# A change to a kernel

A Trainium2 kernel in raw Bass. Each change is traced through the code before it is run; then its result is given, and at the end why.

## The inputs

From the reference program:

~~~python
D_MODEL = 1024
BATCH = 1
SEQ = 128
DEPTH = 2
DEC_BATCH = 1
DEC_SEQ = 512
PAST_LEN = 128
GRID_W = 64
N_EVEN = (DEPTH + 1) // 2
N_ODD = DEPTH // 2
EPS = 1e-6
Q_BLOCK = 128
ROPE_BASE = 10000.0
B_HEADS = 8
B_KV_HEADS = 2
B_HEAD_DIM = 64
A_HEADS = 4
A_QK_DIM = 64
A_V_DIM = 128
A_CHUNK = 64
EVEN_IN = B_HEADS * B_HEAD_DIM + 2 * B_KV_HEADS * B_HEAD_DIM + A_HEADS * (2 * A_QK_DIM + 2 * A_V_DIM) + 4 * A_HEADS
EVEN_MIX = B_HEADS * B_HEAD_DIM + A_HEADS * A_V_DIM
C_HEADS = 8
C_Q_LORA = 384
C_KV_LORA = 256
C_NOPE = 64
C_ROPE = 32
C_V = 64
D_RNN = 512
RG_BLOCKS = 8
RG_BW = D_RNN // RG_BLOCKS
RG_C = 8.0
CONV_W = 4
CONV_LEFT = 2
ODD_IN = C_Q_LORA + C_KV_LORA + C_ROPE + 2 * D_RNN
ODD_MIX = C_HEADS * C_V + D_RNN
N_EXPERTS = 16
EXPERT_FF = 512
EC_CAPACITY = 2
kernel_name = 'hybrid_diffusion_prefix_step'
~~~

The reference program's inputs, by name, type and shape:

~~~text
x_prompt: float32 [1, 128, 1024]
x_sample: float32 [1, 512, 1024]
state_mlstm_C: float32 [1, 1, 2, 4, 64, 128]
state_mlstm_n: float32 [1, 1, 2, 4, 64]
state_mlstm_m: float32 [1, 1, 2, 4]
cache_gqa_k: float32 [1, 1, 128, 2, 64]
cache_gqa_v: float32 [1, 1, 128, 2, 64]
cache_mla_ckv: float32 [1, 1, 128, 256]
cache_mla_krope: float32 [1, 1, 128, 32]
state_rglru_h: float32 [1, 1, 2, 512]
c: float32 [1, 1024]
c_ctx: float32 [1024]
norm1_w: float32 [2, 1024]
norm2_w: float32 [2, 1024]
final_norm_w: float32 [1024]
ada_w: float32 [2, 1024, 6144]
ada_b: float32 [2, 6144]
ev_w_in: float32 [1, 1024, 2320]
ev_w_out: float32 [1, 1024, 1024]
gqa_q_norm: float32 [1, 64]
gqa_k_norm: float32 [1, 64]
mlstm_gate_b: float32 [1, 16]
mlstm_norm_w: float32 [1, 512]
od_w_in: float32 [1, 1024, 1696]
od_w_out: float32 [1, 1024, 1024]
mla_q_norm: float32 [1, 384]
mla_kv_norm: float32 [1, 256]
mla_w_uq: float32 [1, 384, 768]
mla_w_ukv: float32 [1, 256, 1024]
rg_conv_w: float32 [1, 4, 512]
rg_conv_b: float32 [1, 512]
rg_wa: float32 [1, 2, 8, 64, 64]
rg_ba: float32 [1, 2, 512]
rg_wx: float32 [1, 2, 8, 64, 64]
rg_bx: float32 [1, 2, 512]
rg_lambda: float32 [1, 2, 512]
router_w: float32 [2, 1024, 16]
exp_w_gate: float32 [2, 16, 1024, 512]
exp_w_up: float32 [2, 16, 1024, 512]
exp_w_down: float32 [2, 16, 512, 1024]
~~~

## The kernel

This version passes the check below. Parts that the changes do not touch are left out, as marked.

~~~python
import itertools
import math
from contextlib import ExitStack
import concourse.bass as bass
from concourse import mybir
F32 = mybir.dt.float32
F32R = mybir.dt.float32r
U32 = mybir.dt.uint32
I32 = mybir.dt.int32
BF16 = mybir.dt.bfloat16
ALU = mybir.AluOpType
ACT = mybir.ActivationFunctionType
# ... lines 13 to 68 left out
def build(nc, A, O):
    ctx = ExitStack()
    with ctx:
# ... lines 72 to 102 left out
        def keep_busy(pe, n, b):
            for _ in range(n):
                pe.matmul(bank(b, P), ident[:, :], ident[:, :], start=True, stop=True)
# ... lines 106 to 200 left out
        def front():
# ... lines 202 to 262 left out
            with nc.Block("front") as block:
                @block.sync
                def _(sp):
# ... lines 266 to 301 left out
                    for p, (c, k) in enumerate(pieces):
# ... lines 303 to 332 left out
                def _(pe):
# ... lines 334 to 378 left out
                    def gate(step):
# ... lines 380 to 392 left out
                        else:
                            pe.wait_ge(s["gE"], 3)
                            for kind, src in enumerate((g_a, g_w1, g_en, g_wk)):
# ... lines 396 to 445 left out
                def _(act):
# ... lines 447 to 452 left out
                    def weights_high(i):
                        raw, high = weights[i][0:2]
# ... lines 455 to 457 left out
                        for k in range(0, KD, 2):
                            act.activation(high[:, k:k + 2, :], raw[:, k:k + 2, :], ACT.Copy).then_inc(s["whigh"], 1)
# ... lines 460 to 537 left out
                def _(dve):
# ... lines 539 to 561 left out
                    def weights_low(i):
                        raw, high, low = weights[i][0:3]
                        for k in range(0, KD, 2):
                            dve.wait_ge(s["whigh"], 4 * i + k // 2 + 1)
                            dve.tensor_tensor(low[:, k:k + 2, :], raw[:, k:k + 2, :], high[:, k:k + 2, :], ALU.subtract).then_inc(s["wlow"], 1)
# ... lines 567 to 737 left out
        def mlstm():
# ... lines 739 to 763 left out
            with nc.Block("mlstm") as block:
                @block.gpsimd
                def _(pool):
                    for n, (d, i) in enumerate(steps):
# ... lines 768 to 788 left out
                def _(pe):
# ... lines 790 to 856 left out
                    for i, t in enumerate(order):
# ... lines 858 to 872 left out
                    for n in range(TILES):
                        if n < 2:
                            keep_busy(pe, (8, 6)[n], 3)
                        turn(n)
                    keep_busy(pe, 7, 7)
                @block.scalar
                def _(act):
# ... lines 880 to 903 left out
                    for n, (d, i) in enumerate(steps):
# ... lines 905 to 921 left out
                    for n, t in enumerate(order):
# ... lines 923 to 1021 left out
        def attention(name, heads, scale, q_of, k_of, v_of, slots, tmp, extra=None, short=0):
# ... lines 1023 to 1050 left out
            with nc.Block(name) as block:
# ... lines 1052 to 1056 left out
                def _(pe):
# ... lines 1058 to 1082 left out
                    for i in range(N + NB - 1):
                        if i < N:
# ... lines 1085 to 1091 left out
                            for a in range(2 if wide[i] else 1):
                                w = slice(a * HALF, (a + 1) * HALF) if wide[i] else slice(0, short + P)
                                for n, k in enumerate(parts):
# ... lines 1095 to 1190 left out
        def out_splits(l, s):
            def scalar_end(act):
                act.wait_ge(s["w"], 16)
                for k in SPLIT_FIRST[l]:
                    act.activation(wv_high[:, k, :], wv[:, k, :], ACT.Copy).then_inc(s["high"], 1)
            def vector_end(dve):
                for n, k in enumerate(SPLIT_FIRST[l]):
                    dve.wait_ge(s["high"], n + 1)
# ... lines 1199 to 1223 left out
        PLACE_OF = {w: m for m, w in enumerate(EXPERT_ORDER)}
# ... lines 1225 to 1230 left out
        wraw = [nc.alloc_sbuf_tensor_at(f"wraw{i}", [P, 4096], F32, offset=place[n] + 4 * at) for i, (n, at) in enumerate(SLOT_AT)]
# ... lines 1232 to 1247 left out
        def out_and_route(l, early, ready, following, x_in, final_w=None):
# ... lines 1249 to 1350 left out
            def tensor_choice(pe, selected):
# ... lines 1352 to 1354 left out
                keep_busy(pe, 2, 5)
# ... lines 1356 to 1362 left out
                keep_busy(pe, 5, 5)
# ... lines 1364 to 1413 left out
            then = experts(l, ready, routed, following, x_in, final_w)
            with nc.Block(f"out_{l}") as block:
# ... lines 1416 to 1447 left out
                def _(pe):
# ... lines 1449 to 1485 left out
                    keep_busy(pe, 6, 7)
# ... lines 1487 to 1505 left out
                    keep_busy(pe, 20, 3)
                    turn(PT)
                    keep_busy(pe, 6, 3)
                    pe.wait_ge(s["top"], 1)
                    for n, a in enumerate((idxf[0:NE, 0:CAPS], vals[0:NE, 0:CAPS])):
# ... lines 1511 to 1517 left out
                def _(dve):
# ... lines 1519 to 1556 left out
                    for n, k in enumerate(split_later):
# ... lines 1558 to 1647 left out
        def final_norm(x_in, final_w):
# ... lines 1649 to 1659 left out
            def tensor_last(pe):
                def add_rows(t):
                    pe.wait_ge(x_in[t], 16)
                    for h, b in enumerate(BANKS[t]):
# ... lines 1664 to 1707 left out
            def sync_last(sp):
# ... lines 1709 to 1713 left out
            return {"tensor_last": tensor_last, "scalar_before": scalar_before, "scalar_last": scalar_last, "vector_low": vector_low, "vector_last": vector_last, "sync_last": sync_last}
        def experts(l, ready, routed, following, x_in, final_w=None):
# ... lines 1716 to 1737 left out
            def sync(sp):
# ... lines 1739 to 1743 left out
                if following:
                    following["sync_first"](sp)
# ... lines 1746 to 1748 left out
                if following:
                    following["sync_last"](sp, s["mm"])
# ... lines 1751 to 1757 left out
                if finishing:
                    finishing["sync_last"](sp)
            def gpsimd(pool):
# ... lines 1761 to 1780 left out
                if following:
                    following["gpsimd_last"](pool)
                pool.wait_ge(s["sc"], 16 * (NE - 1))
            def tensor(pe):
# ... lines 1785 to 1803 left out
                def first_hidden():
                    pe.wait_ge(s["selc"], 1)
                    for k in range(4):
                        mm = pe.transpose(bank(k // 2)[:, k % 2 * P:(k % 2 + 1) * P], picked_s[:, k, :], ident[:, :])
                    mm.then_inc(s["xT"], 2)
                    for m in (0, 1):
                        pe.wait_ge(ready[m], landed(m))
                    pairs = [[wraw[m][:, k * 512:(k + 1) * 512] for m in (0, 1)] for k in range(KD)]
                    for n, k in enumerate((0, 4, 1, 5, 2, 6, 3, 7)):
                        if n < 3:
                            pe.wait_ge(s["xk"], n + 1)
                        elif n == 3:
                            pe.wait_ge(s["xca"], 1)
                        elif n == 4:
                            pe.wait_ge(s["xcd"], 1)
                        if n == 2:
                            routed["tensor_chosen"](pe)
                        if n == 5:
                            routed["tensor_prompts"](pe, s["sel"])
                        if n == 7:
                            pe.wait_ge(s["selc"], 2)
                            for j in range(2):
                                mm = pe.transpose(bank(j)[:, 0:P], picked_p[:, j, :], ident[:, :])
                            mm.then_inc(s["xT"], 2)
                        samples(2, xgT[:, 0, k, :], pairs[k], n == 0, n == KD - 1)
                    pe.wait_ge(s["xca"], 2)
                    pe.wait_ge(s["xcd"], 2)
                    for k in range(KD):
                        if k == 4:
                            pe.wait_ge(s["gat1"], 16)
                            turn_rows(1, slice(0, CAPS))
                        mm = prompts(4, xgT[:, 0, k, :], pairs[k], k == 0, k == KD - 1)
                    mm.then_inc(s["mm"], 2)
                def into_hidden(e, h):
                    gate_at, up_at = PLACE_OF[0, e], PLACE_OF[1, e]
                    if h == 0:
                        pe.wait_ge(s["xca"], e + 2)
                        pe.wait_ge(s["xcd"], e + 2)
                        if e >= 2:
                            pe.wait_ge(s["hid"], e)
                        for m in (gate_at, up_at):
                            pe.wait_ge(ready[m % NSLOT], landed(m))
                    for k in range(4 * h, 4 * h + 4):
                        pair = [wraw[m % NSLOT][:, k * 512:(k + 1) * 512] for m in (gate_at, up_at)]
                        samples(5, xgT[:, e % 2, k, :], pair, k == 0, k == KD - 1)
                        mm = prompts(3, xgT[:, e % 2, k, :], pair, k == 0, k == KD - 1)
                    if h:
                        mm.then_inc(s["mm"], 2)
                def turn_hidden(e):
                    pe.wait_ge(s["hid"], e + 1)
                    if e:
                        pe.wait_ge(s["hc"], e)
                    for f in range(FB):
                        mm = pe.transpose(bank(6)[:, f * CAP:(f + 1) * CAP], hid[0:CAP, f::FB], ident[0:CAP, 0:CAP])
                    mm.then_inc(s["hT"], 1)
                def down(e):
                    m = PLACE_OF[2, e]
                    pe.wait_ge(s["hc"], e + 1)
                    if 0 < e < NE - 1:
                        pe.wait_ge(s["ys"], e)
                    pe.wait_ge(ready[m % NSLOT], landed(m))
                    b, bp = down_banks(e)
                    for f in range(FB):
                        pair = [wraw[m % NSLOT][:, f * D + c * 512:f * D + (c + 1) * 512] for c in range(2)]
                        samples(b, hidT[:, f, :], pair, f == 0, f == FB - 1)
                        mm = prompts(bp, hidT[:, f, :], pair, f == 0, f == FB - 1)
                    mm.then_inc(s["mm"], 1)
                routed["tensor_choice"](pe, s["sel"])
                first_hidden()
                for e in range(1, NE):
                    into_hidden(e, 0)
                    turn_hidden(e - 1)
                    if 1 < e < NE - 1:
                        turn(e + 1)
                    into_hidden(e, 1)
                    if e == 1:
                        turn(2)
                    down(e - 1)
                turn_hidden(NE - 1)
                if following:
                    following["tensor_last"](pe)
                down(NE - 1)
# ... lines 1886 to 1892 stand in the diff
                        for c in conds:
                            lo, hi = ((0, CAPS), (CAPS, CAP))[c]
                            ins = act.activation(xgT[:, e % 2, k, lo:hi], bank(0)[:, k * CAP + lo:k * CAP + hi], ACT.Identity,
                                                 scale=scale_of[:, c, k:k + 1], bias=shift_of[:, c, k:k + 1])
                    ins.then_inc(s["xca"], 1)
                def modulate_picked(k):
                    return act.activation(xgT[:, 0, k, 0:CAPS], bank(0)[:, k % 4 * P + k // 4 * CAPS:k % 4 * P + (k // 4 + 1) * CAPS], ACT.Identity,
                                          scale=scale_of[:, 0, k:k + 1], bias=shift_of[:, 0, k:k + 1])
                def modulate_prompts(k):
                    return act.activation(xgT[:, :, k, CAPS:CAP], bank(0)[:, 16 * k:16 * k + 2 * CAPP].rearrange("p (e n) -> p e n", e=2), ACT.Identity,
                                          scale=scale_of[:, 1, k:k + 1], bias=shift_of[:, 1, k:k + 1])
                def turned_rows(e):
                    act.wait_ge(s["xT"], 2 * e + 3)
                    if e >= 2:
                        act.wait_ge(s["mm"], PLACE_OF[1, e - 2] + 1)
                    modulate(e, (0, 1) if e > 1 else (0,))
                def turned_hidden(e):
                    act.wait_ge(s["hT"], e + 1)
                    if e:
                        act.wait_ge(s["mm"], PLACE_OF[2, e - 1] + 1)
                    act.activation(hidT, bank(6)[:, 0:FB * CAP].rearrange("p (k c) -> p k c", k=FB), ACT.Copy).then_inc(s["hc"], 1)
                def gate_hidden(e):
                    act.wait_ge(s["mm"], PLACE_OF[1, e] + 1)
                    if e:
                        act.wait_ge(s["hid"], e)
                    b, bp = hidden_banks(e)
                    act.activation(sg[S2, 0:FF], psum[0:CAPS, b, :], ACT.Silu).then_inc(s["hs"], 1)
                    for q in range(2):
                        act.activation(sg[quad(2 + q, CAPP), FF:FF + QP], psum[quad(q, CAPP), bp, 0:QP], ACT.Silu).then_inc(s["hs"], 1)
                routed["scalar_prompts"](act)
                act.wait_ge(s["sel"], 1)
                act.activation(picked_s, bank(1).rearrange("p (k d) -> p k d", k=4), ACT.Copy).then_inc(s["selc"], 1)
                act.wait_ge(s["xT"], 2)
                for k in (0, 4, 1):
                    modulate_picked(k).then_inc(s["xk"], 1)
                modulate_picked(5).then_inc(s["xca"], 1)
                act.wait_ge(s["sel"], 2)
                act.activation(picked_p, bank(3)[:, 0:256].rearrange("p (k d) -> p k d", k=2), ACT.Copy).then_inc(s["selc"], 1)
                act.wait_ge(s["xT"], 4)
                for k in (0, 2, 4):
                    modulate_prompts(k)
                modulate_prompts(6).then_inc(s["xca"], 1)
                for e in range(NE):
                    if e:
                        turned_hidden(e - 1)
                    if e + 1 < NE:
                        turned_rows(e + 1)
                    gate_hidden(e)
                turned_hidden(NE - 1)
                if finishing:
                    finishing["scalar_before"](act)
                def result_high(c):
                    part = slice(c * 512, (c + 1) * 512)
                    act.wait_ge(s["last"], 3 * (c + 1))
                    act.activation(y_high[0:CAP, part], y_last[0:CAP, part], ACT.Copy).then_inc(s["lasthigh"], 1)
                if following:
                    following["scalar_last"](act, s["mm"], result_high)
                else:
                    for c in range(2):
                        result_high(c)
                    finishing["scalar_last"](act)
            def vector(dve, own):
                def modulate(e, conds):
                    for k in range(4, KD):
                        for c in conds:
                            lo, hi = ((0, CAPS), (CAPS, CAP))[c]
                            at = (k - 4) * CAP
                            ins = dve.tensor_scalar(xgT[:, e % 2, k, lo:hi], bank(1)[:, at + lo:at + hi], scale_of[:, c, k:k + 1], shift_of[:, c, k:k + 1],
                                                    ALU.mult, ALU.add)
                    ins.then_inc(s["xcd"], 1)
                def modulate_picked(k):
                    return dve.tensor_scalar(xgT[:, 0, k, 0:CAPS], bank(1)[:, (k % 4 - 2) * P + k // 4 * CAPS:(k % 4 - 2) * P + (k // 4 + 1) * CAPS], scale_of[:, 0, k:k + 1], shift_of[:, 0, k:k + 1],
                                             ALU.mult, ALU.add)
                def modulate_prompts(k):
                    return dve.tensor_scalar(xgT[:, :, k, CAPS:CAP], bank(1)[:, 16 * (k - 1):16 * (k - 1) + 2 * CAPP].rearrange("p (e n) -> p e n", e=2),
                                             scale_of[:, 1, k:k + 1], shift_of[:, 1, k:k + 1], ALU.mult, ALU.add)
                def turned_rows(e):
                    dve.wait_ge(s["xT"], 2 * e + 4)
                    if e >= 2:
                        dve.wait_ge(s["mm"], PLACE_OF[1, e - 2] + 1)
                    modulate(e, (0, 1) if e > 1 else (0,))
                def hidden(e):
                    if e:
                        dve.wait_ge(s["hT"], e)
                    dve.wait_ge(s["hs"], 3 * e + 1)
                    b, bp = hidden_banks(e)
                    dve.tensor_tensor(hid[0:CAPS, :], sg[S2, 0:FF], psum[S2, b, :], ALU.mult)
                    dve.wait_ge(s["hs"], 3 * e + 3)
                    for q in range(2):
                        ins = dve.tensor_tensor(hid[CAPS:CAP, q * QP:(q + 1) * QP], sg[quad(2 + q, CAPP), FF:FF + QP], psum[quad(2 + q, CAPP), bp, 0:QP], ALU.mult)
                    ins.then_inc(s["hid"], 1)
                def weigh_sample(e, y, c):
                    rows = slice(c * CAPS, (c + 1) * CAPS)
                    return dve.scalar_tensor_tensor(out=y[0:CAPS, c * 512:(c + 1) * 512], in0=psum[rows, down_banks(e)[0], :], scalar=gd[rows, 0, e:e + 1], in1=g2s[rows, :],
                                                    op0=ALU.mult, op1=ALU.mult)
                def weigh_prompt(e, y, q):
                    rows = quad(q, CAPP)
                    return dve.scalar_tensor_tensor(out=y[CAPS:CAP, q * QP:(q + 1) * QP], in0=psum[rows, down_banks(e)[1], 0:QP],
                                                    scalar=gd[rows, 1, e:e + 1], in1=g2p[rows, :], op0=ALU.mult, op1=ALU.mult)
                def weigh(e):
                    dve.wait_ge(s["mm"], PLACE_OF[2, e] + 1)
                    if e:
                        dve.wait_ge(s["sc"], 16 * e)
                    else:
                        dve.wait_ge(s["g2"], 16 * 6)
                        dve.wait_ge(s["gates"], 6)
                    for c in range(2):
                        weigh_sample(e, ye, c)
                    for q in range(4):
                        ins = weigh_prompt(e, ye, q)
                    ins.then_inc(s["ys"], 1)
                routed["vector_choice"](dve, own)
                dve.wait_ge(s["xT"], 2)
                for k in (2, 6, 3):
                    modulate_picked(k)
                modulate_picked(7).then_inc(s["xcd"], 1)
                routed["vector_chosen"](dve)
                dve.wait_ge(s["xT"], 4)
                for k in (1, 3, 5):
                    modulate_prompts(k)
                modulate_prompts(7).then_inc(s["xcd"], 1)
                for c in range(2):
                    dve.tensor_copy(gd[c * CAPS:(c + 1) * CAPS, 0, :], gate[0:CAPS, :]).then_inc(s["gates"], 1)
                for q in range(4):
                    dve.tensor_copy(gd[quad(q, CAPP), 1, :], gate[CAPS:CAP, :]).then_inc(s["gates"], 1)
                for e in range(NE):
                    if e + 1 < NE:
                        turned_rows(e + 1)
                    hidden(e)
                    if e:
                        weigh(e - 1)
                dve.tensor_copy(idf[0:CAP, :], idx[:, NE - 1:NE]).then_inc(s["idf"], 1)
                if following:
                    following["vector_before"](dve)
                dve.wait_ge(s["ids"], 16)
                dve.wait_ge(s["idf"], 1)
                dve.tensor_scalar(pick_last[0:CAP, :], ids[0:CAP, :], idf[0:CAP, :], None, ALU.is_equal)
                dve.wait_ge(s["mm"], M)
                for c in range(2):
                    for q in (2 * c, 2 * c + 1):
                        weigh_prompt(NE - 1, y_last, q).then_inc(s["last"], 1)
                    weigh_sample(NE - 1, y_last, c).then_inc(s["last"], 1)
                for c in range(2):
                    part = slice(c * 512, (c + 1) * 512)
                    dve.wait_ge(s["lasthigh"], c + 1)
                    if finishing:
                        finishing["vector_low"](dve, c)
                    else:
# ... lines 2041 to 2046 stand in the diff
        XL = NT + 7
        XS, XPR = 2, NS + 5
        CW, CP = XPR + NP - XS + 1, XPR - XS
        xp = pc(4, XL)
        xg = pc(4, NT)
        rgbd_at = pc.at
        rgbd = pc(16, P)
        xc = [pc(CW)] + [xp[:, f, 0:CW] for f in range(3)]
        tabs_c, kr_rows = pc(ST, 2, CROPE), pc(CROPE)
        rgbd_low = Carve(proj_r, rgbd_at)(16, P)
        wkv = rgbd.rearrange("p a n -> p (a n)")
        wkn, wvc = (wkv[:, i * 1024:(i + 1) * 1024].rearrange("p (k n) -> p k n", k=2) for i in range(2))
        wuq = Carve(ringf)(3, CH * CQK)
        xmf = xm[:, :, :].rearrange("p a b -> p (a b)")
        modf = modrow[:, :, :].rearrange("p a b -> p (a b)")
        gate_tiles = [(ringf, 8192 + 1280 * n) for n in range(2)] + [(ringf, 2560 + 1280 * n) for n in range(4)] + [(holdf, 0), (xmf, 0)]
        Rt = [x[:, a:a + NT] for x, a in gate_tiles]
        It = [x[:, a + NT:a + 2 * NT] for x, a in gate_tiles]
        th = [holdf[:, 1280:1280 + NT], xmf[:, 1280:1280 + NT]] + [ringf[:, 20736 + NT * n:20736 + NT * (n + 1)] for n in range(6)]
        nq, nkv, tq = ringf[:, 7680:7680 + CQL], modf[:, NT:NT + CKVL], modf[:, 0:NT]
        ck_rows = ringf[:, 12032:12288]
        qT2 = Carve(projf)(CH, NT)
        SLOT_C = [projf[:, 5120 + 2560 * i:7680 + 2560 * i].rearrange("p (j n) -> p j n", j=TILES) for i in range(2)]
        kT2 = Carve(ringf, 10752)(CH, NT + P)
        v2 = [ringf[:, 8192 + 512 * n:8704 + 512 * n] for n in range(TILES)] + [xmf[:, 512:1024]]
        MLA_TOP = 16896
        Qr = Carve(ringf, MLA_TOP)(TILES, CH * CQK)
        xrc = Carve(xr[:, :, :].rearrange("p a b -> p (a b)"))
        cqT, ckvT = xrc(3, NT), xrc(2, NT + P)
        xtc = Carve(xT[:, 0:4, :].rearrange("p a b -> p (a b)"))
        ra, rb = xtc(ST, CH * CROPE), xtc(ST, CH * CROPE)
        ROWS = [("rg_conv_w", 16), ("rg_conv_b", 4), ("rg_ba", 8), ("rg_bx", 8), ("rg_lambda", 8), ("state_rglru_h", 8)]
        NROW = 5 * KD + sum(c for _, c in ROWS)
        row_at = dict(zip([nm for nm, _ in ROWS], itertools.accumulate([5 * KD] + [c for _, c in ROWS])))
        keep = sb("keep", [P, 272])
        prow, par, sp_ = keep[0:NROW, 0:128], keep[:, 128:128 + NROW], keep[:, 224:232]
        e_, z_, z2, p_ = (keep[:, 232 + 8 * i:240 + 8 * i] for i in range(4))
        rgbd_high = [Carve(hold_r, 512 * f)(4, P) for f in range(3)] + [Carve(ring_r, 2048)(4, P)]
        CW2 = CW
        xc_halves = [[ring_r[:, a + CW2 * i:a + CW2 * i + CW] for i in range(2)] for a in (12288, 12288 + 2 * CW2, 12288 + 4 * CW2, 21760)]
        GSPANS = ((0, 3 * P), (3 * P, CW - 3 * P))
        LAT = 416
        PAIRS = tuple((k, k + 2) for k in range(0, KD, 2))
        HALVES = ((0, 5), (5, KD))
        ODD_CUTS = [(ODD_TOK, 512, 4 * 4096, PAIRS, (2 * 4096,)), (0, LAT, 5 * 4096, PAIRS, (3 * 4096,)),
                    (LAT, ODD_TOK - LAT, 0, HALVES, (20480, 23808)), (ODD_TOK + 512, 512, 4 * 4096, PAIRS, (3 * 4096,))]
        def odd_weight(i):
            c, n, raw_at, parts, high_at = ODD_CUTS[i]
            if len(high_at) == 1:
                high = cube(ring_r, high_at[0], n)
                pieces = [high[:, a:b, :] for a, b in parts]
            else:
                pieces = [ring_r[:, at:at + (b - a) * n].rearrange("p (k n) -> p k n", n=n) for (a, b), at in zip(parts, high_at)]
            columns = [x[:, k, :] for x, (a, b) in zip(pieces, parts) for k in range(b - a)]
            return (cube(ringf, raw_at, n), list(zip(parts, pieces)), cube(ring_r, raw_at, n),
                    A["od_w_in"][0, :, c:c + n].rearrange("(k p) n -> p k n", p=P), columns)
        odd_w = [odd_weight(i) for i in range(len(ODD_CUTS))]
        def odd_ahead():
            s = {n: sem("n1a_" + n) for n in ("rows", "turnrows", "par", "own", "whigh", "w0", "w1", "w2")}
            def sync_first(sp):
                for cond in range(2):
                    sp.dma_start(prow[2 * KD * cond:2 * KD * (cond + 1), :], mod_rows[1, cond, 0:2 * D].rearrange("(k p) -> k p", p=P)).then_inc(s["rows"], 16)
                sp.dma_start(prow[4 * KD:5 * KD, :], A["norm1_w"][1].rearrange("(k p) -> k p", p=P)).then_inc(s["rows"], 16)
                for nm, c in ROWS:
                    a = A[nm]
                    names = {3: "a b (f p) -> (a b f) p", 2: "a (f p) -> (a f) p", 4: "a b c (f p) -> (a b c f) p"}[len(a.shape)]
                    sp.dma_start(prow[row_at[nm]:row_at[nm] + c, :], a.rearrange(names, p=P)).then_inc(s["rows"], 16)
            def sync_last(sp, mm):
                for i, used in enumerate((41, 43, 46)):
                    sp.wait_ge(mm, used)
                    sp.dma_start(odd_w[i][0], odd_w[i][3]).then_inc(s[f"w{i}"], 16)
            def tensor_last(pe):
                pe.wait_ge(s["rows"], 16 * 9)
                pe.transpose(bank(7)[:, 0:NROW], prow, ident[0:NROW, 0:NROW]).then_inc(s["turnrows"], 1)
            def scalar_last(act, mm, result_high):
# ... lines 2122 to 2131 stand in the diff
                dve.wait_ge(s["turnrows"], 1)
                dve.tensor_copy(par, bank(7)[:, 0:NROW]).then_inc(s["par"], 1)
                dve.wait_ge(s["par"], 1)
# ... lines 2135 to 2140 stand in the diff
                    dve.tensor_tensor(lo[:, a:b, :], raw[:, a:b, :], high, ALU.subtract)
            def gpsimd_last(pool):
                raw, highs, lo = odd_w[1][0:3]
                for n in (2, 3):
# ... lines 2145 to 2151 stand in the diff
                                             "ssq", "root", "recip", "turned", "tmp", "xhigh", "xlow", "mm", "act", "dve", "own", "aown",
                                             "conv", "chigh", "clow", "ghigh", "glow", "gmm", "sg", "y", "ex", "b", "sqrt", "h", "sum", "gelu", "fin", "cend",
                                             "sq", "root2", "norm", "t", "tc", "qmm", "qc", "q2", "kvmm", "mc", "qt", "qtc", "krd", "out", "outh")}
            ssq, rstd = small[:, 0:TILES], small[:, 8:8 + TILES]
            ssq2, rs2 = small[:, 16:26], small[:, 32:42]
            cend = small[:, 184:192]
            diag = small[:, 320:576].rearrange("p (a c) -> p a c", a=2)
            krot = small[:, 320:320 + 2 * ST * CROPE].rearrange("p (a t d) -> p a t d", a=2, t=ST)
            KR0 = CQL + CKVL
            junk = xg.rearrange("p f n -> p (f n)")[:, 0:D]
            UB = 4
            SEL_BANK = (0, 2, 6, 2, 2)
            SPANS = ((0, NS), (NS, NP))
            XSPANS = ((0, 3 * P), (3 * P, 2 * P))
            PIECES = {3: (0, 2), 4: (2, 4)}
            SPLIT_AT = {0: 0, 2: 4, 3: 4 + len(HALVES)}
            units = [("po0", t, 0) for t in range(ST)]
            units += [("xp", 0, 0), ("xp", 1, 0), ("po0", PT, 0)]
            units += [("xp", f, sp_n) for f, sp_n in ((0, 1), (1, 1), (2, 0), (2, 1), (3, 0), (3, 1))]
            units += [("po1", t, 0) for t in range(TILES)]
            units += [("xg", f, sp_n) for f in range(4) for sp_n in range(2)]
            N = len(units)
            XP_END, PO0_END, PO1_END = 13, 7, 18
            WOF = {"xp": 0, "po0": 1, "po1": 2, "xg": 3}
            by_dve = [1 if what == "po0" else 0 for what, _, _ in units]
            def act_done(n):
                return n + 1 - sum(by_dve[:n + 1])
            def dve_done(n):
                return sum(by_dve[:n + 1])
            def parcol(nm, i):
                return par[:, row_at[nm] + i:row_at[nm] + i + 1]
            def quarters(x, lead):
                return x.rearrange(f"p {lead} (a u i) -> p {lead} a u i", a=2, u=2)
            plan = [("sel", 0), ("sel", 1), ("sel", 2), ("add", 0), ("add", 1), ("xs", 0), ("turn", 0), ("add", 2), ("xs", 1), ("sel", 3), ("apply", 0),
                    ("turn", 1), ("unit", 0), ("add", 3), ("xs", 2), ("apply", 1), ("sel", 4), ("turn", 2), ("unit", 1), ("add", 4), ("xs", 3), ("apply", 2),
                    ("evict", 0), ("turn", 3), ("unit", 2), ("xs", 4), ("apply", 3), ("evict", 1), ("turn", 4), ("unit", 3), ("split", 0), ("apply", 4), ("evict", 2), ("soft", 0)]
            plan += [("evict", 3), ("unit", 4), ("unit", 5), ("evict", 4), ("unit", 6), ("evict", 5), ("evict", 6), ("unit", 7), ("evict", 7), ("conv", 0),
                     ("wsplit", 0), ("wsplit", 1), ("unit", 8), ("sqq", 0), ("evict", 8), ("xsplit", 0), ("conv", 1), ("wsplit", 2), ("wsplit", 3), ("split", 2),
                     ("unit", 9), ("evict", 9), ("xsplit", 1), ("unit", 10), ("evict", 10), ("conv", 2), ("unit", 11), ("evict", 11), ("xsplit", 2), ("unit", 12),
                     ("evict", 12), ("conv", 3), ("gate", 0), ("unit", 13), ("evict", 13), ("gate", 1), ("unit", 14), ("evict", 14), ("gate", 2), ("xsplit", 3),
                     ("unit", 15), ("evict", 15), ("gate", 3), ("unit", 16), ("evict", 16), ("split", 3), ("gate", 4), ("gate", 5), ("split", 4),
                     ("unit", 17), ("evict", 17), ("gate", 6), ("unit", 18), ("gate", 7), ("tanh", 0), ("tanh", 1),
                     ("tanh", 2), ("tanh", 3), ("evict", 18), ("unit", 19), ("evict", 19), ("tanh", 4), ("sq", 0), ("unit", 20), ("evict", 20), ("tanh", 5), ("unit", 21), ("evict", 21),
                     ("tanh", 6), ("tanh", 7), ("root2", 0), ("scan", 0), ("unit", 22), ("evict", 22), ("unit", 23), ("evict", 23), ("scan", 1),
                     ("unit", 24), ("evict", 24), ("unit", 25), ("evict", 25), ("pt", 0), ("scan", 2), ("pt", 1), ("pt", 2), ("scan", 3),
                     ("uq", 0), ("uq", 1), ("scan", 4), ("scan", 5), ("pt", 3), ("uq", 2), ("uq", 3), ("scan", 6), ("scan", 7), ("gelu", 0),
                     ("pt", 4), ("uq", 4), ("uq", 5), ("pt", 5)]
            plan += [("uq", n) for n in range(6, 2 * TILES)]
            plan += [("kv", n) for n in range(8 + TILES + 1)]
            plan += [("qt", n) for n in range(2 * TILES)]
            def tc_done(i):
                return 2 + 3 * i
            with nc.Block("odd_front") as block:
                @block.sync
                def _(sp):
                    sp.wait_ge(s["zero"], 1)
                    for d in range(2):
                        for kind, nm in enumerate(("rg_wa", "rg_wx")):
                            for r in range(2):
                                b4 = rgbd.rearrange("p (d w f) n -> p d w f n", d=2, w=2)
                                sp.dma_start(b4[r * 64:r * 64 + 64, d, kind, :, r * 64:r * 64 + 64],
                                             A[nm][0, d].rearrange("(f r) a b -> r a f b", r=2)[r]).then_inc(s["rg"], 16)
                    for dst, src in [(tabs_c, A["rope_c"]), (nq, A["mla_q_norm"].to_broadcast([P, CQL])), (nkv, A["mla_kv_norm"].to_broadcast([P, CKVL])),
                                     (kr_rows, A["cache_mla_krope"][0, 0])]:
                        sp.dma_start(dst, src).then_inc(s["tabs"], 16)
                    sp.wait_ge(s["mm"], XP_END)
                    sp.dma_start(odd_w[3][0], odd_w[3][3]).then_inc(s["wxg"], 16)
                    sp.dma_start(ck_rows, A["cache_mla_ckv"][0, 0]).then_inc(s["ck"], 16)
                    sp.wait_ge(s["gmm"], 16)
                    u4 = A["mla_w_ukv"][0].rearrange("(k p) (h u d) -> k u p h d", p=P, u=2, d=CNOPE)
                    for k in range(2):
                        sp.dma_start(wkn[:, k, :].rearrange("p (h d) -> p h d", d=CNOPE), u4[k, 0]).then_inc(s["kvw"], 16)
                        sp.dma_start(wvc[:, k, :].rearrange("p (h d) -> p h d", d=CV), u4[k, 1]).then_inc(s["kvw"], 16)
                    sp.wait_ge(s["mm"], PO1_END)
                    sp.dma_start(wuq, A["mla_w_uq"][0].rearrange("(k p) n -> p k n", p=P)).then_inc(s["wuq"], 16)
                    sp.wait_ge(s["norm"], TILES)
                    sp.dma_start(O[7][0, 0], po[:, PT, CQL:CQL + CKVL]).then_inc(s["out"], 16)
                    sp.dma_start(O[8][0, 0], po[:, PT, KR0:KR0 + CROPE]).then_inc(s["out"], 16)
                    sp.wait_ge(s["cend"], 8)
                    for d in range(2):
# ... lines 2232 to 2237 left out
                def _(pe):
# ... lines 2239 to 2248 left out
                    def unit(n):
                        what, t, span = units[n]
                        i = WOF[what]
                        w, w_low = odd_w[i][4], [odd_w[i][2][:, k, :] for k in range(KD)]
# ... lines 2253 to 2275 left out
                    def gates_of(n):
# ... lines 2277 to 2282 left out
                        for d in (n % 2,):
                            for kind in range(2):
# ... lines 2285 to 2289 left out
                                for j, (at, w) in enumerate(GSPANS):
# ... lines 2291 to 2367 left out
                    keep_busy(pe, 8, 2)
                @block.scalar
                def _(act):
# ... lines 2371 to 2377 left out
                    def weights_high(i, lo=0, hi=4):
                        raw, highs = odd_w[i][0:2]
# ... lines 2380 to 2383 left out
                        for n, ((a, b), high) in list(enumerate(highs))[lo:hi]:
                            if i == 3:
                                act.wait_ge(s["gmm"], (4, 8, 12, 12)[n])
                            act.activation(high, raw[:, a:b, :], ACT.Copy).then_inc(s["whigh"], 1)
# ... lines 2388 to 2526 left out
                def _(dve):
# ... lines 2528 to 2539 left out
                    def weights_low(i, lo=0, hi=4):
                        raw, highs, low = odd_w[i][0:3]
                        for n, ((a, b), high) in list(enumerate(highs))[lo:hi]:
                            if i >= 2:
                                dve.wait_ge(s["whigh"], SPLIT_AT[i] - 4 + n + 1)
                            dve.tensor_tensor(low[:, a:b, :], raw[:, a:b, :], high, ALU.subtract).then_inc(s["wlow"], 1)
# ... lines 2546 to 2581 left out
                    def scan(n):
# ... lines 2583 to 2586 left out
                        for i, (lo, w) in enumerate(SPANS):
# ... lines 2588 to 2689 left out
        early = {n: sem("e0_" + n) for n in ("w", "gm", "x", "high", "low")}
# ... lines 2691 to 2699 left out
        early = {n: sem("e1_" + n) for n in ("w", "gm", "x", "high", "low")}
# ... lines 2701 to 2740 left out
def kernel(**inputs):
# ... lines 2742 to 2750 left out
    O = [nc.dram_tensor(f"out_{i}_dram", shape, F32, kind="ExternalOutput").ap() for i, shape in enumerate(OUTS)]
# ... lines 2752 to 2754 left out
~~~

## The check

Each version is built for the chip and then run in the instruction-level simulator with its race detector on. The run must end, and the outputs must be finite and agree with the reference within bounds. A version can fail by a data race, a semaphore race, a deadlock, NaN or inf, wrong values, a read of memory that it has not written, or a refusal by the build. The simulator fills memory that was never written with NaN and refuses most reads of bytes that still belong to an earlier tile.

## Change 1, to the kernel above

~~~diff
--- before.py
+++ after.py
@@ -1886,7 +1886,7 @@
                 if finishing:
                     finishing["tensor_last"](pe)
                 else:
-                    keep_busy(pe, 18, 6)
+                    keep_busy(pe, 30, 6)
             def scalar(act):
                 def modulate(e, conds):
                     for k in range(4):
@@ -2041,6 +2041,8 @@
                         dve.tensor_tensor(y_low[0:CAP, part], y_last[0:CAP, part], y_high[0:CAP, part], ALU.subtract)
                 if finishing:
                     finishing["vector_last"](dve)
+                if following:
+                    following["vector_after"](dve)
             return {"sync": sync, "gpsimd": gpsimd, "tensor": tensor, "scalar": scalar, "vector": vector}
         pc = Carve(projf)
         po = pc(TILES, ODD_TOK)
@@ -2122,10 +2124,11 @@
                 for i, free in ((1, 44), (0, 46)):
                     act.wait_ge(s[f"w{i}"], 16)
                     act.wait_ge(mm, free)
-                    for n, ((a, b), high) in enumerate(odd_w[i][1]):
+                    for (a, b), high in odd_w[i][1]:
                         act.activation(high, odd_w[i][0][:, a:b, :], ACT.Copy).then_inc(s["whigh"], 1)
-                        if i == 0 and n < 2:
-                            result_high(n)
+                    if i == 1:
+                        result_high(0)
+                        result_high(1)
                 act.wait_ge(s["w2"], 16)
             def vector_before(dve):
                 own = Steps(dve, s["own"])
@@ -2135,6 +2138,7 @@
                 for c in range(2):
                     scale = par[:, 2 * KD * c + KD:2 * KD * (c + 1)]
                     own(dve.scalar_tensor_tensor(out=scale, in0=scale, scalar=1.0, in1=par[:, 4 * KD:5 * KD], op0=ALU.add, op1=ALU.mult))
+            def vector_after(dve):
                 raw, highs, lo = odd_w[1][0:3]
                 for n, ((a, b), high) in enumerate(highs[0:2]):
                     dve.wait_ge(s["whigh"], n + 1)
@@ -2145,7 +2149,7 @@
                     (a, b), high = highs[n]
                     pool.wait_ge(s["whigh"], n + 1)
                     pool.tensor_tensor(lo[:, a:b, :], raw[:, a:b, :], high, ALU.subtract)
-            return {"gpsimd_last": gpsimd_last, "sync_first": sync_first, "sync_last": sync_last, "tensor_last": tensor_last, "scalar_last": scalar_last,
+            return {"gpsimd_last": gpsimd_last, "vector_after": vector_after, "sync_first": sync_first, "sync_last": sync_last, "tensor_last": tensor_last, "scalar_last": scalar_last,
                     "vector_before": vector_before}
         def odd_front(x_in):
             s = {n: sem("n1_" + n) for n in ("zero", "rg", "tabs", "wxg", "ck", "kvw", "wuq", "whigh", "wlow", "diag", "tmpa", "ab", "sel", "add", "sc", "q",
~~~

### Trace

1. The diff, hunk by hunk.
- `tensor` in `experts`, branch without `finishing`: `keep_busy(pe, 18, 6)` becomes `keep_busy(pe, 30, 6)`. It touches PSUM bank 6 and reads `ident`; no semaphore.
- End of `vector`: a new call `following["vector_after"](dve)`.
- `scalar_last` of `odd_ahead`: `result_high(0)` and `result_high(1)` move from between the pieces of weight 0 to after all four pieces of weight 1. This touches `last`, `lasthigh`, `whigh`, `y_last`, `y_high`.
- `vector_before` is cut in two: the low halves of weight 1, pieces 0 and 1, go to the new `vector_after`. This touches `whigh`, `raw`, `highs`, `lo`.
- The returned dictionary gains `vector_after`.

2. Bank 6 on TensorE. Each added matmul has start and stop set and writes `bank(6, P)` from `ident`. Could an engine still be reading bank 6? Its last reader in `experts` is `turned_hidden(e)`, `act.activation(hidT, bank(6)[:, 0:FB * CAP]...).then_inc(s["hc"], 1)`. TensorE runs `down(NE - 1)` before the filler, and that begins with `pe.wait_ge(s["hc"], e + 1)`, here 16, so the last ScalarE read has completed. VectorE afterwards reads `down_banks(15)` and bank 7. The definition of `down_banks` is left out, but the 18 old matmuls already start straight after `down(15)`, before VectorE has evacuated it. No semaphore counts the filler, so going from 18 to 30 changes no value.

3. The `mm` counts. `first_hidden` gives 2; each e from 1 to 15 adds 2 in `into_hidden(e, 1)` and 1 in `down(e - 1)`. After e = 1: 5. After e = 8: 26. After `into_hidden(15, 1)`: 46; after `down(14)`: 47; after `down(15)`: 48. These fit M = 48 and the waits 41, 43, 44 and 46.

4. ScalarE's new order, by hand. It waits `w1` >= 16 and `mm` >= 44, then runs four activations, taking `whigh` to 1, 2, 3, 4. Then `result_high(0)` waits `last` >= 3 and `result_high(1)` waits `last` >= 6, each raising `lasthigh`. Then `w0` >= 16, `mm` >= 46, four more pieces (`whigh` 5 to 8), and `w2` >= 16. Each result is split exactly once, as before.

5. Does waiting on `last` before weight 0's split close a cycle? VectorE raises `last` after `dve.wait_ge(s["ids"], 16)`, the `idf` wait and `dve.wait_ge(s["mm"], M)`. `mm` 48 needs TensorE to finish `down(15)`. That needs `hc` 16, `ys`-free entry (e = 15 skips that wait), `ready` for the last weight, and `rows` and `hid` earlier. `hc` 16 comes from `turned_hidden(NE - 1)`, which ScalarE issues before `scalar_last`. Nothing printed in TensorE needs `whigh` 5 to 8 or `lasthigh`. The sync queue's `sync_last` waits only on `mm` 41, 43 and 46. The issuer of the `ids` load is in left-out lines, but the old order also needed it without any result of ScalarE's pieces after `result_high(0)`. No cycle appears there.

6. VectorE's side. Old order: `whigh` 1 and 2, then `last`, then `lasthigh`. New order: `last` 1 to 6, `lasthigh` 1 and 2 with the `y_low` subtractions, then `whigh` 1 and 2. By the time `lasthigh` is 1, ScalarE has already passed `whigh` 4, so the final waits are met. GpSimd waits `whigh` >= 3 and >= 4 in `gpsimd_last`; both arrive before ScalarE stops on `last`. This holds even though VectorE now leaves `whigh` for later.

7. What did the removed `whigh` waits cover before `pick_last` and `y_last`? They implied `mm` >= 44 and ScalarE past `turned_hidden(15)`. In the loop, `weigh(14)` still waits `PLACE_OF[2, 14] + 1`, which is 47, and `hidden(15)` waits `hs` 48. So TensorE's part is covered by a stronger wait. For ScalarE's part, the writes to `y_last` follow `mm` 48, which follows `hc` 16. `pick_last` comes earlier, and its address is left out. What ScalarE does after `hs` 48 is read bank 6, write `hidT`, and split weight 1; a `pick_last` over `hidT` would already fail against `down(15)`. An overlap of `pick_last` with weight 1's regions would also destroy weights that the next block needs. So the lost order guards nothing that can be found.

8. `y_high` and `y_last` against the weights. Does `result_high` moving ahead of weight 0's pieces expose `y_high`? Its write still follows `last`, hence `mm` 48, and `y_high` must survive into the next block, so it cannot share bytes with weight 0's high half. `last` counts two prompts and one sample per c, so 3 and 6 match the printed increments.

9. Weight 1's low halves. `raw` and `lo` both start at 5 * 4096 with rows of 416, so the subtraction is in place. Piece 0 needs the raw data and `high[0]`: `dve.wait_ge(s["whigh"], n + 1)` orders it after ScalarE's read of that same raw piece and after the write of the high part; ScalarE had itself waited for `w1`. GpSimd handles pieces 2 and 3, which are disjoint columns. ScalarE's delayed high half of weight 0 goes to 2 * 4096, away from 5 * 4096 and 3 * 4096. `s["whigh"]` has one producer, ScalarE, in a fixed order (weight 1 first), so values 1 and 2 mean pieces 0 and 1.

10. Completion at the end of the block. `vector_after` is now the last work of VectorE here and its subtractions increment nothing. Who orders them before TensorE reads `lo` in `odd_front`? The old subtractions carried no increment either, nor do GpSimd's pieces or the `y_low` subtraction, which stood last on VectorE. More directly, `weights_low` for weight 0 in `odd_front` has a `whigh` wait only `if i >= 2`, so it relies on the boundary of `nc.Block` for ScalarE's last pieces. The boundary's mechanism is not printed; the kernel uses it for last instructions of three engines.

11. Names and neighbours. `vector_after` defines `raw, highs, lo` and its own loop, and does not use `own`. The `own` chain on `par` stays whole in `vector_before`. It is called only under `if following`, and the printed supplier `odd_ahead` returns the key. All three operands start at partition 0 in SBUF, so the quadrant hazard in the Trainium skill's VectorE page does not arise from the new placement after `y_low`, whose operands also start at partition 0.

12. Weighing. No fault was found. The riskiest access is the late in-place write of `lo` for pieces 0 and 1; `dve.wait_ge(s["whigh"], n + 1)` orders it with ScalarE, and the block boundary orders it with TensorE. The second risk, the earlier stop on `last`, is closed by `turned_hidden(NE - 1)` being issued first. The remaining doubt lies in the left-out addresses and the `ids` load. The forecast is that the version passes.

Verdict before the run: it passes the check (chance of passing: 90 in 100).

### Result

The version passed the check. It also gave the right result on a Trainium2 chip.

## Why change 1 passed

A near version read memory that it had not written, or went out of bounds:

~~~text
RuntimeError: Attempt to read data for sbuf tensor ring_rounded_49 (id: 13) accessed memory that's potentially conflicting with
  - ring (line 74, 
~~~

From that version to this one:

~~~diff
--- before.py
+++ after.py
@@ -2042,4 +2042,6 @@
                 if finishing:
                     finishing["vector_last"](dve)
+                if following:
+                    following["vector_after"](dve)
             return {"sync": sync, "gpsimd": gpsimd, "tensor": tensor, "scalar": scalar, "vector": vector}
         pc = Carve(projf)
~~~

The version could most easily have broken at the low halves of weight 1, pieces 0 and 1. `vector_before` no longer writes them; the loop now stands under `def vector_after(dve):` and runs only if something calls it. The line that keeps this right is `following["vector_after"](dve)` at the end of `vector`, with the key `"vector_after": vector_after` in the returned dictionary.

The near version lacks only that call. Weight 1's raw columns are `cube(ringf, raw_at, n)` and its low columns `cube(ring_r, raw_at, n)`, the same bytes under two tensors. Without the call the bytes of pieces 0 and 1 keep what the DMA wrote through the raw view (GpSimd still writes pieces 2 and 3), and a later read through the rounded view is refused: `ring_rounded_49` is "potentially conflicting with" `ring`. The reader is likely the weight 1 matmul in `odd_front`, whose `w_low` comes from `odd_w[i][2]`; the message does not name the instruction. The rule comes from the message and the check: the simulator refuses most reads under this tensor of bytes last written under another.

With the call, `dve.wait_ge(s["whigh"], n + 1)` orders each in-place write after ScalarE's read. `last` reaches 3 and 6 with no need of the later weight 0 pieces, so `result_high` moving ahead of them closes no printed cycle.

The trace in hindsight. The forecast was right. Steps 9 and 11 decided it: the low half lies in place over the raw data, and the new function is called and its key returned. Step 11 did not say what a missing call would leave behind; the near version shows it.

Recounted, `mm` is 5, 26, 46, 47 and 48 where step 3 puts it, and `hs` reaches 48 for expert 15.

Steps 5, 7, 8 and 10 leaned on things that are not printed: the issuer of the `ids` load, the address of `pick_last`, the placement of `y_high`, and the boundary of `nc.Block`. The passing check settles these for this build in the simulator; the chip run gave the right result.

To carry over. When a change moves writes into a new hook, check that the hook is both returned and called before the first read, above all where those bytes already hold other data under a second tensor name.
